# A change to a kernel

A Trainium2 kernel in raw Bass. Each change is traced through the code before it is run; then its result is given, and at the end why.

## The inputs

From the reference program:

~~~python
D_MODEL = 1024
BATCH = 1
SEQ = 256
DEPTH = 2
N_MIXERS = 2
N_A_LAYERS = (DEPTH + 1) // 2
N_B_LAYERS = DEPTH // 2
CHUNK = 128
GATE_WIDTH = D_MODEL
GATE_GROUPS = 8
GATE_GROUP_DIM = GATE_WIDTH // GATE_GROUPS
WINDOW_DILATIONS = ((128, 1), (512, 4), (2048, 16))
N_DIL_GROUPS = len(WINDOW_DILATIONS)
ATT_HEADS = 8
HEAD_DIM = 64
ATT_WIDTH = ATT_HEADS * HEAD_DIM
N_BUCKETS = 32
MAX_EXACT = N_BUCKETS // 2
REL_MAX_DISTANCE = max(w for w, _ in WINDOW_DILATIONS)
D_FF = 4 * D_MODEL
EPS = 1e-6
NEG_INF = -1e30
CHUNK_2 = 64
POOL_WINDOWS = (2, 4, 8, 16)
N_POOL_GROUPS = len(POOL_WINDOWS)
POOL_GROUP_DIM = D_MODEL // N_POOL_GROUPS
CONV_WIDTH = 3
D_FF_2 = ((8 * D_MODEL // 3 + 255) // 256) * 256
N_SUB = 3
N_MOD = 3
RMS_EPS = 1e-6
N_POOL_LAYERS = (DEPTH + 1) // 2
N_CONV_LAYERS = DEPTH // 2
_drawn_inputs = setup_inputs
def setup_inputs(seed=0):
    out = dict(first_inputs(seed))
    for name, value in second_inputs(seed + 1).items():
        if name != "x":
            out[name + "_2"] = value
    return out
def setup_inputs(seed=0):
    import zlib
    import numpy as np
    out = dict(_drawn_inputs(seed))
    spreads = {}
    factors = {'a_ln_b': 4.474}
    for name, (base, spread) in spreads.items():
        noise = np.random.default_rng([zlib.crc32(name.encode()), seed]).standard_normal(out[name].shape)
        drawn = base * np.exp(spread * noise) if base else spread * noise
        out[name] = __import__('jax').numpy.asarray(drawn.astype(out[name].dtype))
    for name, factor in factors.items():
        out[name] = (out[name] * factor).astype(out[name].dtype)
    return out
~~~

## The kernel

This version passes the check below. Parts that the changes do not touch are left out, as marked.

~~~python
from contextlib import ExitStack
import math
import numpy as np
import concourse.bass as bass
from concourse import mybir
ALU = mybir.AluOpType
ACT = mybir.ActivationFunctionType
AX_X = mybir.AxisListType.X
F32 = mybir.dt.float32
F32R = mybir.dt.float32r
P = 128
D = 1024
KT = D // P
TOKENS = 256
TT = TOKENS // P
SLAB = 2048
UPK = 4
UPN = SLAB // UPK
DOWNK = SLAB // D
RING = 5
LEAD = 3
FILL = 4
NORM_FILLS = TT * KT // FILL
EPS = 1e-6
D_FF = 4 * D
D_FF_2 = ((8 * D // 3 + 255) // 256) * 256
HALF = UPN // 2
COLS = D // 2
MLP_CHUNKS = D_FF // UPN
FFN_CHUNKS = D_FF_2 // HALF
HEADS = 8
# ... lines 32 to 37 stand in the diff
GROUPS = 8
ADA_COLS = 9 * D
ADA_UNITS = ADA_COLS // UPN
POOL_WINDOWS = (2, 4, 8, 16)
POOLS = len(POOL_WINDOWS)
CONV_W = 3
ROWS = {}
for _name, _n in (("mix", 2 * KT), ("mlp", 2 * KT), ("norm", 6 * KT), ("convw", CONV_W * KT), ("bs", GROUPS), ("c", KT)):
    ROWS[_name] = (sum(n for _, n in ROWS.values()), _n)
N_ROWS = sum(n for _, n in ROWS.values())
ADA_AT = {"mlp0": 0, "qkv": MLP_CHUNKS, "mlp1": MLP_CHUNKS + 2, "ffn0": ADA_UNITS, "ffn1": ADA_UNITS + FFN_CHUNKS - 2}
MODS = {"mlp1": (0,), "ffn0": (1, 2), "ffn1": (3,), "ffn2": (4, 5)}
MOD_FILLS = 2 * KT // FILL
# ... lines 51 to 58 stand in the diff
    longest = max(w for w, _ in WINDOWS)
    for g, (window, dil) in enumerate(WINDOWS):
        for i in range(VLEN):
            d = TOKENS - 1 - i
            if d < 0 or d % dil or d // dil > window // dil:
                m[N_BUCKETS, g, i] = NEG_INF * HD ** 0.5
# ... lines 65 to 67 left out
            m[b, g, i] = HD ** 0.5
    return m
def pool_weights():
    full = np.zeros((len(POOL_WINDOWS), TOKENS, TOKENS), np.float64)
# ... lines 72 to 75 left out
    both = np.concatenate([full[:, :P, :], full[:, P:, P:]], axis=2)
    return np.ascontiguousarray(both.transpose(1, 0, 2).astype(np.float32))
class Phase:
    def __init__(self, slab, up, tr, split, norm):
        self.slab, self.up, self.tr, self.split, self.norm = slab, up, tr, split, norm
def mid_fill(p, name, c):
    return p.tr + NORM_FILLS + TT * c + (MOD_FILLS * len(MODS.get(name, ())) if c else 0)
def plan():
    def fused(name, slabs, chunks):
        fills = NORM_FILLS + TT * chunks + MOD_FILLS * len(MODS.get(name, ()))
        return name, slabs * chunks, chunks, fills, TT * chunks, 1
    parts = [
        ("setup", 0, 0, 3, 0, 0),
        ("gate_in", 8, 4, NORM_FILLS, 0, 1),
        ("positions", 0, 0, GROUPS, 0, 0),
# ... lines 91 to 98 stand in the diff
        ("pool", 1, 0, POOLS, 0, 1),
        fused("ffn1", 3, FFN_CHUNKS),
        fused("ffn2", 3, FFN_CHUNKS),
        ("conv_in", 12, 6, NORM_FILLS, 0, 1),
        ("conv_out", 4, 0, 2 * KT, 0, 0),
# ... lines 104 to 106 left out
    at, c = {}, [0, 0, 0, 0, 0]
    for name, *n in parts:
        at[name] = Phase(*c)
# ... lines 110 to 112 left out
def build(nc, x, mix_norm_g, mlp_norm_g, final_norm_g, a_w_in, a_ln_g, a_ln_b, a_w_s, a_b_s, a_w_out,
# ... lines 114 to 116 left out
    at = plan()
    N_SLABS = at["end"].slab
    ctx = ExitStack()
    with ctx:
        def sb(name, shape, dt=F32):
            return ctx.enter_context(nc.sbuf_tensor(name, shape, dt))
        def sem(name):
            return ctx.enter_context(nc.semaphore(name))
        raw_at = -(-nc.sbuf_base // 32) * 32
        raw = sb("raw", [P, RING, SLAB])
        w_lo = nc.alloc_sbuf_tensor_at("w_lo", [P, RING, SLAB], F32R, offset=raw_at)
        w_hi = sb("w_hi", [P, RING, SLAB], F32R)
        ada_raw = sb("ada_raw", [P, 2, SLAB])
        ada_acc = sb("ada_acc", [P, ADA_COLS])
        res = sb("res", [P, TT, D])
# ... lines 132 to 145 stand in the diff
        vecT = sb("vecT", [P, N_ROWS])
        adabT = sb("adabT", [P, 2, 72])
        cond = sb("cond", [P, KT])
        sumsq = sb("sumsq", [P, TT, 2])
        msq = sb("msq", [P, TT])
# ... lines 151 to 155 left out
        den = sb("den", [P, 2 * HEADS])
        rden = sb("rden", [P, 2 * HEADS])
        nmx = sb("nmx", [P, 2 * HEADS])
# ... lines 159 to 165 left out
        ws_raw = region[:, 6144:7168].rearrange("p (g n) -> p g n", g=GROUPS)
        ws_T = region[:, 7168:8192].rearrange("p (g n) -> p g n", g=GROUPS)
        rows = region[0:N_ROWS, 8192:8320]
        rows_b = region[0:72, 8320:8576].rearrange("p (l n) -> p l n", l=2)
        tail = ADA_COLS - NG * VLEN
# ... lines 171 to 176 stand in the diff
        gF = region[:, 4096:5120]
        pool_y = region[:, 4096:6144].rearrange("p (k n) -> p k n", k=KT)
        ps_B = region[:, 6144:7168]
        pool_w = region[:, 7168:7168 + POOLS * 3 * P].rearrange("p (w n) -> p w n", w=POOLS)
        b_tok = region[:, 3072:5120].rearrange("p (t n) -> p t n", t=TT)
        uT = region[:, 5120:5120 + KT * (TOKENS + 2)].rearrange("p (k n) -> p k n", k=KT)
        conv = region[:, 7184:7184 + KT * TOKENS].rearrange("p (k n) -> p k n", k=KT)
        up_ps = ctx.enter_context(nc.psum_tensor("up_ps", [P, TT, UPN], F32))
        acc = ctx.enter_context(nc.psum_tensor("acc", [P, TT, D], F32))
        tr_ps = ctx.enter_context(nc.psum_tensor("tr_ps", [P, 2, 512], F32))
        raw_landed = [sem(f"raw_landed{i}") for i in range(RING)]
        ada_landed = [sem(f"ada_landed{i}") for i in range(2)]
        x_landed, small_landed = sem("x_landed"), sem("small_landed")
        ln_landed, mask_landed = sem("ln_landed"), sem("mask_landed")
# ... lines 191 to 197 stand in the diff
        consts_ready, ws_masked = sem("consts_ready"), sem("ws_masked")
        up0_ready, acc_ready = sem("up0_ready"), sem("acc_ready")
        tr_ready, tr_hi, tr_read = sem("tr_ready"), sem("tr_hi"), sem("tr_read")
        y_half, xT_ready = sem("y_half"), sem("xT_ready")
        res_ready, sumsq_ready, rstd_ready = ([sem(f"{n}{t}") for t in range(TT)]
                                              for n in ("res_ready", "sumsq_ready", "rstd_ready"))
        xn_ready = sem("xn_ready")
        msq_ready = sem("msq_ready")
        gelu_done, relu_done, mlp_mid = sem("gelu_done"), sem("relu_done"), sem("mlp_mid")
        var_ready, ln_rstd, vn_ready, mix_ready, gated = (sem("var_ready"), sem("ln_rstd"), sem("vn_ready"),
                                                          sem("mix_ready"), sem("gated"))
        cond_ready = sem("cond_ready")
# ... lines 210 to 216 stand in the diff
        pool_landed, sums_ready, pool_lo = sem("pool_landed"), sem("sums_ready"), sem("pool_lo")
        conv_copied, u_ready, conv_hi, conv_lo = sem("conv_copied"), sem("u_ready"), sem("conv_hi"), sem("conv_lo")
        conv_step = sem("conv_step")
        dve_step = sem("dve_step")
        block = ctx.enter_context(nc.Block())
        NORM = {n: at[n].norm for n in ("gate_in", "mlp0", "qkv", "mlp1", "final1", "ffn0", "pool", "ffn1", "ffn2",
                                        "conv_in", "ffn3", "final2")}
        XN = {n: i for i, n in enumerate(n for n in NORM if n != "final1")}
        XT = {n: i for i, n in enumerate(n for n in XN if n not in ("pool", "final2"))}
        SUBS = ["ffn0", "pool", "ffn1", "ffn2", "conv_in", "ffn3"]
        up_view = lambda r: r.rearrange("p (k n) -> p k n", k=UPK)
        down_view = lambda r: r.rearrange("p (k n) -> p k n", k=DOWNK)
        ffn_view = lambda r: r.rearrange("p (k h n) -> p k h n", k=UPK, h=2)
# ... lines 230 to 237 stand in the diff
            srcs = {"mix": mix_norm_g.rearrange("l (k p) -> (l k) p", p=P),
                    "mlp": mlp_norm_g.rearrange("l (k p) -> (l k) p", p=P),
                    "norm": norm_g_2.rearrange("l s (k p) -> (l s k) p", p=P),
                    "convw": conv_w_2.rearrange("j w (k p) -> (j w k) p", p=P),
                    "bs": a_b_s[0],
                    "c": c_2.rearrange("b (k p) -> (b k) p", p=P)}
            for name, (r0, n) in ROWS.items():
                sp.dma_start(rows[r0:r0 + n, :], srcs[name]).then_inc(small_landed, 16)
            sp.dma_start(rows_b, ada_b_2.rearrange("l (k p) -> k l p", p=P)).then_inc(small_landed, 16)
            sp.dma_start(ws_raw, a_w_s[0].rearrange("g t s -> t g s")).then_inc(ws_landed, 16)
            def load(g, src, view):
                slot = g % RING
                if g >= RING:
                    sp.wait_ge(slab_used, g - RING + 1)
                dst = view(raw[:, slot, :])
                for h in range(2):
                    if len(src.shape) == 4:
                        part = (slice(None), slice(None), h)
                    else:
                        k = src.shape[1] // 2
                        part = (slice(None), slice(h * k, (h + 1) * k))
                    sp.dma_start(dst[part], src[part]).then_inc(raw_landed[slot], 16)
            def down_src(w, row):
                return w[bass.ds(row, DOWNK * P), :].rearrange("(k p) n -> p k n", p=P)
# ... lines 262 to 265 left out
            for n, chunk in enumerate((2, 3, 0, 1)):
# ... lines 267 to 269 left out
                if n == 1:
                    sp.dma_start(ln_g, a_ln_g.to_broadcast([P, D])).then_inc(ln_landed, 16)
                    sp.dma_start(ln_b, a_ln_b.to_broadcast([P, D])).then_inc(ln_landed, 16)
                    sp.dma_start(rel[0:N_BUCKETS, :], rel_bias).then_inc(mask_landed, 16)
                    sp.dma_start(mask_sb, masks).then_inc(mask_landed, 16)
# ... lines 275 to 277 left out
            def mlp(name, layer):
# ... lines 279 to 282 left out
                def down(g, j):
                    for s in range(2):
                        load(g + s, down_src(w_down[layer], j * UPN + s * DOWNK * P), down_view)
# ... lines 286 to 290 left out
            sp.wait_ge(bias_sb_ready, 1)
            sp.dma_start(bias_rows.rearrange("(h n) -> h n", h=HEADS), bias_v).then_inc(bias_stored, 16)
            mlp("mlp0", 0)
            g0 = at["qkv"].slab
            for c in range(9):
                for s in range(2):
# ... lines 297 to 307 stand in the diff
            def gate_rows(layer):
                if layer:
                    sp.wait_ge(res_ready[1], 2 * NORM["ffn2"])
                for s in range(3):
                    sp.dma_start(gate_B[:, s, :], ada_b_2[layer:layer + 1, (3 * s + 2) * D:(3 * s + 3) * D]
                                 .to_broadcast([P, D])).then_inc(row_landed, 16)
            def ffn(name, idx, rows_of=None):
                g0 = at[name].slab
                layer, which = divmod(idx, 2)
# ... lines 317 to 328 left out
            sp.dma_start(pool_w, means).then_inc(pool_landed, 16)
            sp.dma_start(ps_B, pool_scale_2.to_broadcast([P, D])).then_inc(ps_landed, 16)
# ... lines 331 to 344 left out
            sp.dma_start(gF, final_g_2.rearrange("(a n) -> a n", a=1).to_broadcast([P, D])).then_inc(gF_landed, 16)
            for t in range(TT):
                for c in range(2):
                    sp.wait_ge(xn_ready, 4 * XN["final2"] + 2 * t + c + 1)
                    sp.dma_start(out[0, t * P:(t + 1) * P, c * COLS:(c + 1) * COLS], xn[:, t, c * COLS:(c + 1) * COLS])\
                        .then_inc(out_stored, 16)
            sp.wait_ge(out_stored, 32 * TT)
        @block.gpsimd
        def _(pool):
            nc.gpsimd.memset(flip[:, :, :], 0.0).then_inc(consts_ready, 1)
# ... lines 355 to 363 left out
            pool.wait_ge(ws_landed, 16)
            nc.gpsimd.affine_select(out=ws_raw, in_=ws_raw, compare_op=ALU.is_ge, fill=0.0, base=0,
                                    pattern=[[0, GROUPS], [-1, P]], channel_multiplier=1).then_inc(ws_masked, 1)
            def inverse_root(src, dst, ready):
                nc.gpsimd.tensor_tensor(dst, src, neg_half[:, 0:1], ALU.pow).then_inc(ready, 1)
            scaled = [0]
            def root_of(src, by, op, t, ready):
                nc.gpsimd.tensor_scalar(msq[:, t:t + 1], src, by, EPS, op, ALU.add).then_inc(msq_ready, 1)
# ... lines 372 to 388 left out
        def _(act):
            def split_hi(n):
                if n < N_SLABS:
                    slot = n % RING
                    act.wait_ge(raw_landed[slot], 32 * (n // RING + 1))
                    nc.scalar.activation(w_hi[:, slot, :], raw[:, slot, :], ACT.Copy).then_inc(hi_ready, 1)
            def ahead(g):
                split_hi(g + LEAD)
            def hi_part(dst, tr):
                act.wait_ge(tr_ready, tr + 1)
                src = tr_ps[:, tr % 2, 0:dst.shape[1] * P].rearrange("p (f n) -> p f n", n=P)
                nc.scalar.activation(dst, src, ACT.Copy).then_inc(tr_hi, 1)
            def squares(n, t):
                for c in range(2):
# ... lines 403 to 407 left out
                    nc.scalar.activation(xn[:, t, cols], res[:, t, cols], ACT.Square, scale=D ** -0.5,
                                         accum_out=sumsq[:, t, c:c + 1]).then_inc(sumsq_ready[t], 1)
            def norm_out(name, t, gain_of):
                for b in range(KT // FILL):
                    fill = at[name].tr + (KT // FILL) * t + b
                    act.wait_ge(tr_ready, fill + 1)
                    for q in range(FILL):
                        k = b * FILL + q
                        scale, bias = gain_of(k)
                        dst, src = xn[:, t, k * P:(k + 1) * P], tr_ps[:, fill % 2, q * P:(q + 1) * P]
# ... lines 418 to 452 left out
            c0 = ROWS["c"][0]
# ... lines 454 to 459 left out
            for c in range(4):
                ahead(g)
                dst = (g_v, g_u)[c // 2]
# ... lines 463 to 477 left out
            def mlp(name):
# ... lines 479 to 481 left out
                def hidden(c, t, g):
# ... lines 483 to 486 left out
                    nc.scalar.activation(pre[:, t, :], up_ps[:, t, :], ACT.Relu).then_inc(relu_done, 1)
                    act.wait_ge(relu_done, 2 * (m0 + c) + t + 1)
                    nc.scalar.activation(mid[:, t, :], pre[:, t, :], ACT.Square).then_inc(mlp_mid, 1)
# ... lines 490 to 520 left out
            stage = [mid, pre, xn]
            for c in range(6):
                g = p.slab + 2 * c
                ahead(g)
                for t in range(TT):
# ... lines 526 to 529 left out
                    nc.scalar.activation(stage[c % 3][:, t, 0:UPN], up_ps[:, t, :], ACT.Copy).then_inc(qkv_copied, 1)
                ahead(g + 1)
            for b in range(3):
                g = p.slab + 12 + 2 * b
                if b < 2:
                    load_ada(ADA_AT["qkv"] + b, 0)
                ahead(g)
                for t in range(TT):
# ... lines 538 to 540 left out
                        act.wait_ge(slab_used, g + 2)
                    act.wait_ge(bias_stored, 16)
                    nc.scalar.activation(v_tok[:, t, b * UPN:(b + 1) * UPN], up_ps[:, t, :], ACT.Copy)\
                        .then_inc(qkv_copied, 1)
                if b < 2:
# ... lines 546 to 577 stand in the diff
                s = sub % 3
                return lambda k: (gain[:, s, k:k + 1], mod[:, s, k:k + 1])
            def ffn(name):
                p = at[name]
                unit0 = ADA_AT.get(name)
                def gates(c, t, g):
# ... lines 584 to 587 left out
                    nc.scalar.activation(pre[:, t, 0:HALF], up_ps[:, t, 0:HALF], ACT.Silu).then_inc(silu_done, 1)
# ... lines 589 to 617 left out
            for q in range(POOLS):
                fill = at["pool"].tr + q
                act.wait_ge(tr_ready, fill + 1)
# ... lines 621 to 625 left out
                a.then_inc(tr_read, 1)
# ... lines 627 to 634 left out
            for c in range(6):
                ahead(g)
                if c // 2 != 1:
                    dst = xn if c < 2 else b_tok
# ... lines 639 to 645 left out
                if c == 4:
                    for k in range(KT):
                        act.wait_ge(tr_ready, at["conv_out"].tr + k + 1)
                        nc.scalar.activation(uT[:, k, CONV_W - 1:], tr_ps[:, (at["conv_out"].tr + k) % 2, 0:TOKENS],
                                             ACT.Copy).then_inc(tr_read, 1)
# ... lines 651 to 653 left out
            for k in range(0, KT, 2):
                act.wait_ge(tr_read, at["conv_out"].tr + KT + k + 2)
                nc.scalar.activation(xT_hi[:, k:k + 2, :], conv[:, k:k + 2, :], ACT.Copy).then_inc(conv_hi, 1)
# ... lines 657 to 662 left out
        def _(dve):
            steps = [0]
            def own(ins):
                ins.then_inc(dve_step, 1)
                steps[0] += 1
                dve.wait_ge(dve_step, steps[0])
# ... lines 669 to 674 left out
            def ahead(g):
                split_lo(g + LEAD)
            def lo_part(hi, lo, tr, h):
                dve.wait_ge(tr_hi, h + 1)
                src = tr_ps[:, tr % 2, 0:lo.shape[1] * P].rearrange("p (f n) -> p f n", n=P)
                nc.vector.tensor_tensor(lo, src, hi.bitcast(F32), ALU.subtract).then_inc(tr_read, 1)
# ... lines 681 to 686 left out
            def norm_split(name, t, ks=range(0, KT, 2)):
                for k in ks:
# ... lines 689 to 693 left out
                    src = xn[:, t, k * P:(k + 2) * P].rearrange("p (k n) -> p k n", n=P)
                    hi, lo = xT_hi[:, k:k + 2, t * P:(t + 1) * P], xT_lo[:, k:k + 2, t * P:(t + 1) * P]
# ... lines 696 to 722 left out
            def ada(u, s):
                col = (u % ADA_UNITS) * UPN
                dst = ada_acc[:, col:col + UPN]
                dve.wait_ge(ada_landed[s], 16 * (u + 1))
                for q in range(UPK):
                    k = s * UPK + q
                    src = ada_raw[:, s, q * UPN:(q + 1) * UPN]
# ... lines 730 to 752 left out
            def residual(g, product, gate=None, sub=None):
                def products(t, c):
# ... lines 755 to 761 left out
                    src = acc[:, t, cols]
                    if gate is not None:
                        own(nc.vector.scalar_tensor_tensor(out=xn[:, t, cols], in0=src, scalar=gate,
                                                           in1=gate_B[:, sub % 3, cols], op0=ALU.mult, op1=ALU.mult))
                        src = xn[:, t, cols]
# ... lines 767 to 780 left out
            for c in range(4):
                ahead(g)
                if c == 1:
                    p = at["positions"]
                    for q in range(GROUPS):
                        dve.wait_ge(tr_ready, p.tr + q + 1)
                        nc.vector.tensor_copy(ws_T[:, q, :], tr_ps[:, (p.tr + q) % 2, 0:P]).then_inc(tr_read, 1)
# ... lines 788 to 801 left out
                if c == 2:
                    dve.wait_ge(ln_landed, 32)
                    for t in range(TT):
# ... lines 805 to 808 left out
                        nc.vector.tensor_tensor(g_v[:, t, :], g_v[:, t, :], ln_b, ALU.add).then_inc(vn_ready, 1)
# ... lines 810 to 821 left out
            for n in range(NORM_FILLS):
                t, b = divmod(n, KT // FILL)
                tiles = (slice(None), slice(b * FILL, (b + 1) * FILL), slice(t * P, (t + 1) * P))
# ... lines 825 to 828 left out
            def mlp(name):
# ... lines 830 to 832 left out
                def transposed(c):
                    for t in range(TT):
                        tiles = (slice(None), slice(None), slice(t * P, (t + 1) * P))
# ... lines 836 to 858 left out
            tr0 = p.tr + NORM_FILLS
            for c in range(6):
                g = p.slab + 2 * c
                ahead(g)
                for n in ((), (c - 1,), (c - 1, c))[c % 3]:
                    for t in range(TT):
                        tr = tr0 + TT * n + t
                        dve.wait_ge(tr_ready, tr + 1)
                        nc.vector.tensor_copy(qkT[:, 4 * n:4 * n + 4, t * P:(t + 1) * P],
                                              tr_ps[:, tr % 2, :].rearrange("p (f n) -> p f n", n=P))\
                            .then_inc(tr_read, 1)
                ahead(g + 1)
            for b in range(3):
                g = p.slab + 12 + 2 * b
                ahead(g)
                if b < 2:
# ... lines 875 to 913 stand in the diff
                dve.wait_ge(rstd_ready[t], NORM[name] + 1)
                for c in range(2):
                    cols = slice(c * COLS, (c + 1) * COLS)
                    nc.vector.scalar_tensor_tensor(out=dst[:, t, cols], in0=res[:, t, cols], scalar=rstd[:, t:t + 1],
                                                   in1=gF[:, cols], op0=ALU.mult, op1=ALU.mult).then_inc(ready, 1)
            def gate(sub):
# ... lines 920 to 923 left out
                a = nc.vector.tensor_tensor(gate_B[:, s, :], acc[:, half, :], gate_B[:, s, :], ALU.add)
# ... lines 925 to 929 left out
            def ffn(name, sub, carried=None):
# ... lines 931 to 934 left out
                def gated_mid(c, t):
                    dve.wait_ge(silu_done, 2 * (f0 + c) + t + 1)
                    nc.vector.tensor_tensor(mid[:, t, 0:HALF], pre[:, t, 0:HALF], up_ps[:, t, HALF:UPN],
                                            ALU.mult).then_inc(ffn_mid, 1)
                def transposed(c, f=0):
                    for t in range(TT):
                        tiles = (slice(None), slice(f, f + 2), slice(t * P, (t + 1) * P))
# ... lines 942 to 987 left out
            for q in range(POOLS):
                dve.wait_ge(tr_read, at["pool"].tr + q + 1)
# ... lines 990 to 1009 left out
            for c in range(6):
# ... lines 1011 to 1021 left out
                if c == 4:
                    w0 = ROWS["convw"][0]
                    for j in reversed(range(CONV_W)):
                        for k in range(KT):
                            tap = vecT[:, w0 + KT * j + k:w0 + KT * j + k + 1]
                            if j == CONV_W - 1:
                                dve.wait_ge(tr_read, q.tr + k + 1)
# ... lines 1029 to 1039 left out
            def conv_split(k):
                dve.wait_ge(conv_hi, k // 2 + 1)
                nc.vector.tensor_tensor(xT_lo[:, k:k + 2, :], conv[:, k:k + 2, :], xT_hi[:, k:k + 2, :].bitcast(F32),
                                        ALU.subtract).then_inc(conv_lo, 1)
            for k in range(KT):
                tr = q.tr + KT + k
                dve.wait_ge(tr_ready, tr + 1)
                nc.vector.tensor_tensor(conv[:, k, :], conv[:, k, :], tr_ps[:, tr % 2, 0:TOKENS], ALU.mult)\
                    .then_inc(tr_read, 1)
# ... lines 1049 to 1063 left out
        def _(pe):
            def mm(dst, a, b, start=False, stop=False):
                return nc.tensor.matmul(dst, a, b, start=start, stop=stop, skip_group_check=True)
# ... lines 1067 to 1101 left out
            def down_halves(g, t, hi, lo, k0, between=None):
                for c in range(2):
                    if c and between is not None:
                        between()
                    last = down_tile(g, t, hi, lo, k0, False, (c,), True)
                    if (t, c) != (TT - 1, 1):
                        last.then_inc(acc_ready, 1)
                return last
            def down_slab(g, hi, lo, k0, start, ready=None):
                pe.wait_ge(lo_ready, g + 1)
                for t in range(TT):
                    if ready is not None:
# ... lines 1114 to 1130 stand in the diff
                if tr >= 2:
                    pe.wait_ge(tr_read, tr - 1)
                return tr_ps[:, tr % 2, :]
            def turn(src, t, f0, n, tr, order=ident):
# ... lines 1135 to 1144 stand in the diff
                for t in range(TT):
                    last = nc.tensor.transpose(dst[:, t * P:(t + 1) * P], src[:, t, f * P:(f + 1) * P], ident)
                last.then_inc(tr_ready, 1)
            def turn_norm(name, t):
                for b in range(KT // FILL):
                    pe.wait_ge(xn_ready, 4 * XN[name] + 2 * t + b + 1)
                    if (t, b) == (0, 0):
                        pe.wait_ge(tr_read, at[name].tr)
                    turn(xn, t, b * FILL, FILL, at[name].tr + (KT // FILL) * t + b)
            def first_chunk(name, turned=True):
                g = at[name].slab
# ... lines 1156 to 1168 left out
            for n, src in ((0, rows), (1, rows_b[:, 0, :]), (2, rows_b[:, 1, :])):
                if n >= 2:
                    pe.wait_ge(tr_read, n - 1)
                w = src.shape[0]
                nc.tensor.transpose(tr_ps[:, n % 2, 0:w], src, ident[0:w, 0:w]).then_inc(tr_ready, 1)
            g = at["gate_in"].slab
            first_chunk("gate_in", turned=False)
            for c in range(1, 4):
                up_chunk(g + 2 * c, free=(gelu_done, 2 * (c - 1) + 1))
                if c == 1:
                    p = at["positions"]
                    pe.wait_ge(ws_masked, 1)
                    pe.wait_ge(tr_read, p.tr)
                    for q in range(GROUPS):
                        nc.tensor.transpose(bank(p.tr + q)[:, 0:P], ws_raw[:, q, :], ident).then_inc(tr_ready, 1)
                    pe.wait_ge(mask_landed, 32)
                    for n in range(NG):
                        c0 = n * VLEN
                        while c0 < (n + 1) * VLEN:
# ... lines 1188 to 1190 left out
                            c0 = c1
# ... lines 1192 to 1207 left out
            def modulation(name, sub, half):
                fill = mid_fill(at[name], name, 0) + TT + MOD_FILLS * MODS[name].index(sub)
                pe.wait_ge(ada_step, 8 * ((sub // 3) * ADA_UNITS + 6 * (sub % 3) + 4))
                for q in range(half * MOD_FILLS // 2, (half + 1) * MOD_FILLS // 2):
                    dst = bank(fill + q)
# ... lines 1213 to 1215 left out
                    last.then_inc(tr_ready, 1)
            def mlp(name, after, early=True):
# ... lines 1218 to 1223 left out
                def between(s, t):
# ... lines 1225 to 1244 left out
                down_tile(gb + 3, 0, hT_hi, hT_lo, 2, False)
                turn_mid(c, 0)
                down_tile(gb + 3, 1, hT_hi, hT_lo, 2, False).then_inc(slab_used, 1)
                turn_mid(c, 1)
                down_last(gb + 4, hT_hi, hT_lo, 0, False, (mid_fill(p, name, c), 1),
                          (lambda: turn_norm(after, 0)) if early else None)
                if not early:
                    turn_norm(after, 0)
            mlp("mlp0", "qkv")
            p = at["qkv"]
            stage = [mid, pre, xn]
            tr0 = p.tr + NORM_FILLS
# ... lines 1257 to 1263 stand in the diff
                    if c == 0:
                        first_chunk("qkv")
                    else:
                        up_chunk(p.slab + 2 * c, free=(qkv_copied, 2 * (c - 1) + 1))
                    if b:
                        qk_turn(b - 1, i)
                qk_turn(2, i)
            for b in range(3):
                up_chunk(p.slab + 12 + 2 * b, free=(qkv_copied, 2 * (6 + b - 1) + 1))
# ... lines 1273 to 1325 stand in the diff
                pe.wait_ge(ada_step, 8 * ((sub // 3) * ADA_UNITS + 6 * s + 6))
                for c in range(2):
                    n = (3 * s + 2) * D + c * 512
                    last = mm(acc[:, GATE_HALF[sub], c * 512:(c + 1) * 512], ones[:, :], ada_acc[:, n:n + 512],
                              start=True, stop=True)
                last.then_inc(gate_ps_ready, 1)
            def ffn(name, after):
                p = at[name]
                f0 = FFN_AT[name] * FFN_CHUNKS
                g = p.slab
# ... lines 1336 to 1339 left out
                def between(s, t):
# ... lines 1341 to 1365 left out
                ready = mid_fill(p, name, c - 1)
# ... lines 1367 to 1371 left out
                pe.wait_ge(tr_read, ready + 3)
                down_halves(gb + 3, 0, hT_hi, hT_lo, 2)
                down_tile(gb + 2, 1, hT_hi, hT_lo, 0, False).then_inc(slab_used, 1)
                pe.wait_ge(tr_read, ready + 4)
                down_halves(gb + 3, 1, hT_hi, hT_lo, 2,
                            (lambda: turn_norm(after, 0)) if after in XT else None).then_inc(slab_used, 1)
# ... lines 1378 to 1380 left out
            for q in range(POOLS):
                dst = up_ps[:, q // 2, (q % 2) * TOKENS:(q % 2 + 1) * TOKENS]
# ... lines 1383 to 1386 left out
            pe.wait_ge(xn_ready, 4 * XN["pool"] + 4)
            for q in range(POOLS):
                dst = bank(p.tr + q)
                for f in range(2):
                    tiles = [xn[:, t, (2 * q + f) * P:(2 * q + f + 1) * P] for t in range(TT)]
                    c0 = f * TOKENS
# ... lines 1393 to 1395 left out
                last.then_inc(tr_ready, 1)
            pe.wait_ge(lo_ready, p.slab + 1)
# ... lines 1398 to 1439 left out
def kernel(**inputs):
# ... lines 1441 to 1449 left out
    bias_rows = nc.dram_tensor("bias_rows", (HEADS * NG * VLEN,), F32).ap()
# ... lines 1451 to 1455 left out
~~~

## The check

Each version is built for the chip and then run in the instruction-level simulator with its race detector on. The run must end, and the outputs must be finite and agree with the reference within bounds. A version can fail by a data race, a semaphore race, a deadlock, NaN or inf, wrong values, a read of memory that it has not written, or a refusal by the build. The simulator fills memory that was never written with NaN and refuses most reads of bytes that still belong to an earlier tile.

## Change 1, to the kernel above

~~~diff
--- before.py
+++ after.py
@@ -32,6 +32,9 @@
 HD = 64
 WINDOWS = ((128, 1), (512, 4), (2048, 16))
 NG = len(WINDOWS)
+PAIRS = HEADS // 2
+ITEMS = 4 * PAIRS
+GROUP_AT = ((0, 1, 2), (2, 0, 1))
 N_BUCKETS = 32
 VLEN = 3 * P
 NEG_INF = -1e30
@@ -51,8 +54,9 @@
 GATES = {"ffn0": (0, 1), "ffn1": (2,), "ffn2": (3, 4), "ffn3": (5,)}
 GATE_HALF = {sub: n for subs in GATES.values() for n, sub in enumerate(subs)}
 FFN_AT = {"ffn0": 0, "ffn1": 1, "ffn2": 2, "ffn3": 3}
-def tr_of(u):
-    return 3 * (u // 2) + u % 2
+def attn_fill(i):
+    p, r = divmod(i, 4)
+    return 6 * p + (0, 1, 2, 4)[r]
 def bucket_masks():
     m = np.zeros((N_BUCKETS + 1, NG, VLEN), np.float32)
     exact = N_BUCKETS // 2
@@ -91,8 +95,8 @@
         ("gate_out", 4, 0, NORM_FILLS, NORM_FILLS, 0),
         fused("mlp0", 4, MLP_CHUNKS),
         ("qkv", 18, 9, NORM_FILLS + 6 * TT, 0, 1),
-        ("attn", 0, 0, 3 * HEADS, 0, 0),
-        ("attn_out", 2, 0, TT, TT, 0),
+        ("attn", 0, 0, 6 * PAIRS, 0, 0),
+        ("attn_out", 2, 0, 0, 0, 0),
         fused("mlp1", 4, MLP_CHUNKS),
         ("final1", 0, 0, 0, 0, 1),
         fused("ffn0", 3, FFN_CHUNKS),
@@ -132,14 +136,12 @@
         xn = sb("xn", [P, TT, D])
         xT_at = -(-nc.sbuf_base // 32) * 32
         xT_hi = sb("xT_hi", [P, KT, TOKENS], F32R)
-        o_tok = nc.alloc_sbuf_tensor_at("o_tok", [P, TT, HEADS * HD], F32, offset=xT_at)
         xT_lo = sb("xT_lo", [P, KT, TOKENS], F32R)
+        probs_n = nc.alloc_sbuf_tensor_at("probs_n", [P, 2 * KT * TOKENS], F32, offset=xT_at)
         mid = sb("mid", [P, TT, UPN])
         pre = sb("pre", [P, TT, UPN])
-        hT_at = -(-nc.sbuf_base // 32) * 32
         hT_hi = sb("hT_hi", [P, 4, TOKENS], F32R)
         hT_lo = sb("hT_lo", [P, 4, TOKENS], F32R)
-        bias_t = nc.alloc_sbuf_tensor_at("bias_t", [P, 2, NG, TOKENS], F32, offset=hT_at)
         flip = sb("flip", [P, 2, P])
         ident = flip[:, 1, :]
         ones = sb("ones", [P, P])
@@ -171,6 +173,7 @@
         rel = ada_acc[0:N_BUCKETS + 1, tail - NG * HEADS:tail]
         mask_sb = ada_acc[0:N_BUCKETS + 1, tail:ADA_COLS].rearrange("p (g n) -> p g n", g=NG)
         bias_v = ada_acc[0:HEADS, tail:ADA_COLS]
+        bias_t = ada_acc[:, 5 * D:8 * D].rearrange("p (b e g n) -> p b e g n", b=2, e=2, g=NG)
         qkT = region[:, 0:6144].rearrange("p (f n) -> p f n", f=24)
         v_tok = region[:, 6144:9216].rearrange("p (t n) -> p t n", t=TT)
         gate_B = region[:, 0:3072].rearrange("p (s n) -> p s n", s=3)
@@ -191,7 +194,7 @@
         bias_stored = sem("bias_stored")
         bias_landed = [sem(f"bias_landed{i}") for i in range(2)]
         row_landed, gF_landed, ps_landed = sem("row_landed"), sem("gF_landed"), sem("ps_landed")
-        ws_landed, o_ready = sem("ws_landed"), sem("o_ready")
+        ws_landed = sem("ws_landed")
         out_stored = sem("out_stored")
         hi_ready, lo_ready, slab_used = sem("hi_ready"), sem("lo_ready"), sem("slab_used")
         ada_step = sem("ada_step")
@@ -210,7 +213,8 @@
         bias_ps_ready, bias_sb_ready = sem("bias_ps_ready"), sem("bias_sb_ready")
         qkv_copied = sem("qkv_copied")
         score_ready, logit_ready, prob_ready = sem("score_ready"), sem("logit_ready"), sem("prob_ready")
-        pv_ready = sem("pv_ready")
+        norm_ready, bank_shared = sem("norm_ready"), sem("bank_shared")
+        pv_ready, o_hi, o_lo = sem("pv_ready"), sem("o_hi"), sem("o_lo")
         silu_done, ffn_mid = sem("silu_done"), sem("ffn_mid")
         mod_ready = sem("mod_ready")
         gate_ps_ready, gate_ready = sem("gate_ps_ready"), sem("gate_ready")
@@ -230,8 +234,26 @@
         def up_src(w, s, col):
             return w[s * 512:(s + 1) * 512, bass.ds(col, UPN)].rearrange("(k p) n -> p k n", p=P)
         def load_bias(eng, h):
-            skew = bass.AP(tensor=bias_rows.tensor, offset=h * NG * VLEN, ap=[[1, P], [VLEN, NG], [1, TOKENS]])
-            eng.dma_start(bias_t[:, h % 2], skew).then_inc(bias_landed[h % 2], 16)
+            e, b = h % 2, h // 2 % 2
+            for j, n, count in (((0, 0, NG),), ((0, 2, 1), (1, 0, 2)))[e]:
+                skew = bass.AP(tensor=bias_rows.tensor, offset=(h * NG + n) * VLEN, ap=[[1, P], [VLEN, count], [1, TOKENS]])
+                eng.dma_start(bias_t[:, b, e, j:j + count], skew).then_inc(bias_landed[b], 16)
+        def item(i):
+            p, r = divmod(i, 4)
+            return p, r // 2, r % 2
+        def logits_of(t, e):
+            src = xn[:, e, 0:NG * TOKENS] if t else mid[:, :, :].rearrange("p t n -> p (t n)")[:, e * NG * P:(e + 1) * NG * P]
+            return src.rearrange("p (g n) -> p g n", g=NG)
+        def probs_of(t, e):
+            c0 = (0, 2 * NG * P)[t] + e * NG * P * (t + 1)
+            return probs_n[:, c0:c0 + NG * P * (t + 1)]
+        def turned_of(p, e, k):
+            flat = ada_raw[:, p % 2, :]
+            if k == 0:
+                return flat[:, e * NG * TOKENS:(e + 1) * NG * TOKENS].rearrange("p (g n) -> p g n", g=NG)
+            if e == 0:
+                return flat[:, 2 * NG * TOKENS:2 * NG * TOKENS + NG * P].rearrange("p (g n) -> p g n", g=NG)
+            return pre[:, p % 2, 0:NG * P].rearrange("p (g n) -> p g n", g=NG)
         @block.sync
         def _(sp):
             sp.dma_start(res[:, :, :], x.rearrange("b (t p) n -> p (b t) n", p=P)).then_inc(x_landed, 16)
@@ -297,11 +319,12 @@
                     load(g0 + 2 * c + s, up_src(b_w_qkv[0], s, c * UPN), up_view)
             sp.wait_ge(bias_stored, 16)
             g = at["attn_out"].slab
-            load(g, down_src(b_w_out[0], 0), down_view)
-            sp.wait_ge(xn_ready, 4 * XN["qkv"] + 4)
-            for h in range(2):
+            for s in range(2):
+                load(g + s, down_src(b_w_out[0], s * DOWNK * P), down_view)
+            for h in range(HEADS):
+                if h >= 4 and h % 2 == 0:
+                    sp.wait_ge(logit_ready, 2 * h - 4)
                 load_bias(sp, h)
-            load(g + 1, down_src(b_w_out[0], DOWNK * P), down_view)
             mlp("mlp1", 1)
             sp.wait_ge(xn_ready, 4 * XN["mlp1"] + 4)
             sp.dma_start(gF, final_norm_g.rearrange("(a n) -> a n", a=1).to_broadcast([P, D])).then_inc(gF_landed, 16)
@@ -546,32 +569,39 @@
                     load_ada(ADA_AT["qkv"] + b, 1)
                     ahead(g + 1)
             p = at["attn"]
-            def probs(u):
-                t = u % 2
-                act.wait_ge(logit_ready, u + 1)
-                pt = xn[:, t, 0:NG * P * (t + 1)]
-                nc.scalar.activation(pt, pt, ACT.Exp, bias=nmx[:, u:u + 1], scale=-1.0, accum_out=den[:, u:u + 1])\
+            def probs(i):
+                pair, t, e = item(i)
+                act.wait_ge(logit_ready, i + 1)
+                pt = logits_of(t, e)[:, :, 0:P * (t + 1)]
+                nc.scalar.activation(pt, pt, ACT.Exp, bias=nmx[:, i:i + 1], scale=-1.0, accum_out=den[:, i:i + 1])\
                     .then_inc(prob_ready, 1)
-                if t == 1 and u // 2 + 2 < HEADS:
-                    load_bias(act, u // 2 + 2)
-            def copy_probs(u):
-                for a in range(1 + u % 2):
-                    tr = p.tr + tr_of(u) + a
+            def copy_probs(i):
+                pair, t, e = item(i)
+                if (t, e) == (0, 0) and pair >= 2:
+                    act.wait_ge(pv_ready, pair - 1)
+                for k in range(t + 1):
+                    tr = p.tr + attn_fill(i) + k
                     act.wait_ge(tr_ready, tr + 1)
-                    if a == 0 and u >= 2:
-                        act.wait_ge(pv_ready, u - 1)
-                    nc.scalar.activation((mid, pre)[u % 2][:, :, :].rearrange("p t n -> p (t n)")[:, a * 384:(a + 1) * 384],
-                                         tr_ps[:, tr % 2, 0:384], ACT.Copy).then_inc(tr_read, 1)
-            for u in range(2 * HEADS):
-                probs(u)
-                if u == 1:
+                    dst = turned_of(pair, e, k)
+                    if k == 0:
+                        dst = dst[:, :, t * P:(t + 1) * P]
+                    nc.scalar.activation(dst, tr_ps[:, tr % 2, 0:NG * P].rearrange("p (g n) -> p g n", g=NG), ACT.Copy)\
+                        .then_inc(tr_read, 1)
+            def out_hi(pair):
+                act.wait_ge(pv_ready, pair + 1)
+                nc.scalar.activation(hT_hi[:, pair, :], up_ps[:, 1, 0:TOKENS], ACT.Copy).then_inc(o_hi, 1)
+            act.wait_ge(ada_step, 8 * (ADA_AT["qkv"] + 2))
+            for i in range(ITEMS):
+                probs(i)
+                if i >= 2:
+                    copy_probs(i - 2)
+                if i > 4 and i % 4 == 3:
+                    out_hi(i // 4 - 1)
+                if i == ITEMS - 4:
                     ahead(at["attn"].slab - 1)
-                if u >= 1:
-                    copy_probs(u - 1)
-            copy_probs(2 * HEADS - 1)
-            p = at["attn_out"]
-            for t in range(TT):
-                hi_part(hT_hi[:, :, t * P:(t + 1) * P], p.tr + t)
+            copy_probs(ITEMS - 2)
+            copy_probs(ITEMS - 1)
+            out_hi(PAIRS - 1)
             enter("mlp1", lambda k: vec("mlp", KT + k), [last("mlp1") - 1], [last("mlp1")])
             mlp("mlp1")
             def affine(sub):
@@ -875,39 +905,44 @@
                     ada(ADA_AT["qkv"] + b, 0)
                     ahead(g + 1)
                     ada(ADA_AT["qkv"] + b, 1)
-            def logits(u):
-                h, t = divmod(u, 2)
+            def logits(i):
+                pair, t, e = item(i)
                 nk = P * (t + 1)
-                dve.wait_ge(score_ready, u + 1)
-                if t == 0:
-                    dve.wait_ge(bias_landed[h % 2], 16 * (h // 2 + 1))
-                if u >= 2:
-                    dve.wait_ge(tr_ready, at["attn"].tr + tr_of(u - 1))
-                dst = xn[:, t, 0:NG * nk].rearrange("p (g n) -> p g n", g=NG)
+                if e == 0:
+                    dve.wait_ge(score_ready, i // 2 + 1)
+                if (t, e) == (0, 0):
+                    dve.wait_ge(bias_landed[pair % 2], 48 * (pair // 2 + 1))
+                if t:
+                    src = acc[:, :, :].rearrange("p t n -> p (t n)")[:, e * NG * TOKENS:(e + 1) * NG * TOKENS]
+                else:
+                    src = (up_ps[:, 0, 0:NG * P], acc[:, 1, COLS:COLS + NG * P])[e]
                 nc.vector.tensor_tensor_reduce(
-                    out=dst, in0=acc[:, t, 0:NG * TOKENS].rearrange("p (g n) -> p g n", g=NG)[:, :, 0:nk],
-                    in1=bias_t[:, h % 2, :, TOKENS - nk:TOKENS], scale=-HD ** -0.5, scalar=-NEG_INF, op0=ALU.add,
-                    op1=ALU.min, accum_out=nmx[:, u:u + 1]).then_inc(logit_ready, 1)
-            def attended(u):
-                h, t = divmod(u, 2)
-                dve.wait_ge(prob_ready, u + 1)
-                own(nc.vector.reciprocal(rden[:, u:u + 1], den[:, u:u + 1]))
-                dve.wait_ge(pv_ready, u + 1)
-                c0 = (h % 4) * P + (h % 2) * HD
-                nc.vector.tensor_scalar(o_tok[:, t, h * HD:(h + 1) * HD], up_ps[:, t, c0:c0 + HD],
-                                        rden[:, u:u + 1], None, ALU.mult).then_inc(o_ready, 1)
-            for u in range(2 * HEADS):
-                logits(u)
-                if u == 2:
-                    ahead(at["attn"].slab - 1)
-                if u >= 2:
-                    attended(u - 2)
-            attended(2 * HEADS - 2)
-            attended(2 * HEADS - 1)
-            p = at["attn_out"]
-            for t in range(TT):
-                tiles = (slice(None), slice(None), slice(t * P, (t + 1) * P))
-                lo_part(hT_hi[tiles], hT_lo[tiles], p.tr + t, p.split + t)
+                    out=logits_of(t, e)[:, :, 0:nk], in0=src.rearrange("p (g n) -> p g n", g=NG),
+                    in1=bias_t[:, pair % 2, e, :, TOKENS - nk:TOKENS], scale=-HD ** -0.5, scalar=-NEG_INF, op0=ALU.add,
+                    op1=ALU.min, accum_out=nmx[:, i:i + 1]).then_inc(logit_ready, 1)
+            def normalise(i):
+                pair, t, e = item(i)
+                dve.wait_ge(prob_ready, i + 1)
+                own(nc.vector.reciprocal(rden[:, i:i + 1], den[:, i:i + 1]))
+                if i >= 4:
+                    dve.wait_ge(tr_ready, at["attn"].tr + attn_fill(i - 4) + t + 1)
+                src = logits_of(t, e)[:, :, 0:P * (t + 1)]
+                nc.vector.tensor_scalar(probs_of(t, e).rearrange("p (g n) -> p g n", g=NG), src, rden[:, i:i + 1], None,
+                                        ALU.mult).then_inc(norm_ready, 1)
+            def out_lo(pair):
+                dve.wait_ge(o_hi, pair + 1)
+                nc.vector.tensor_tensor(hT_lo[:, pair, :], up_ps[:, 1, 0:TOKENS], hT_hi[:, pair, :].bitcast(F32), ALU.subtract)\
+                    .then_inc(o_lo, 1)
+            logits(0)
+            logits(1)
+            for i in range(ITEMS):
+                if i + 2 < ITEMS:
+                    logits(i + 2)
+                normalise(i)
+                if i > 4 and i % 4 == 3:
+                    out_lo(i // 4 - 1)
+            ahead(at["attn"].slab - 1)
+            out_lo(PAIRS - 1)
             enter("mlp1", residual(last("mlp1"), 2), [last("mlp1") - 1], [last("mlp1")])
             mlp("mlp1")
             def final(name, dst, t, ready):
@@ -1114,17 +1149,21 @@
                         pe.wait_ge(tr_read, ready[0] + (t + 1) * ready[1])
                     last = down_tile(g, t, hi, lo, k0, start)
                 last.then_inc(slab_used, 1)
-            def down_last(g, hi, lo, k0, start, ready=None, between=None):
+            def down_last(g, hi, lo, k0, start, ready=None, between=None, pairs=False):
                 for t in range(TT):
                     if ready is not None:
                         pe.wait_ge(tr_read, ready[0] + (t + 1) * ready[1])
                     if t == 0:
                         pe.wait_ge(lo_ready, g + 1)
+                        if pairs:
+                            pe.wait_ge(o_lo, PAIRS // 2)
                     last = down_tile(g, t, hi, lo, k0, start)
                     if t == 1:
                         last.then_inc(slab_used, 1)
                     else:
                         pe.wait_ge(lo_ready, g + 2)
+                        if pairs:
+                            pe.wait_ge(o_lo, PAIRS)
                     last = down_halves(g + 1, t, hi, lo, k0 + 2, between if t else None)
                 last.then_inc(slab_used, 1)
             def bank(tr):
@@ -1135,10 +1174,7 @@
                 dst = bank(tr)
                 for q in range(n):
                     tile = src[:, t, (f0 + q) * P:(f0 + q + 1) * P]
-                    if order is ident:
-                        last = nc.tensor.transpose(dst[:, q * P:(q + 1) * P], tile, ident)
-                    else:
-                        last = mm(dst[:, q * P:(q + 1) * P], tile, order, start=True, stop=True)
+                    last = nc.tensor.transpose(dst[:, q * P:(q + 1) * P], tile, order)
                 last.then_inc(tr_ready, 1)
             def turn_tokens(src, f, tr):
                 dst = bank(tr)
@@ -1257,7 +1293,7 @@
             def qk_turn(n, i):
                 pe.wait_ge(qkv_copied, 2 * n + 2 + 6 * i)
                 for t in range(TT):
-                    turn(stage[n], t, 0, 4, tr0 + TT * (n + 3 * i) + t, order=flip[:, i, :])
+                    turn(stage[n], t, 0, 4, tr0 + TT * (n + 3 * i) + t, flip[:, i, :])
             for i in range(2):
                 for b in range(3):
                     c = 3 * i + b
@@ -1273,53 +1309,59 @@
             p = at["attn"]
             pe.wait_ge(tr_read, p.tr)
             pe.wait_ge(qkv_copied, 18)
-            def scores(u):
-                h, t = divmod(u, 2)
-                rows_h = slice((h % 2) * HD, (h % 2 + 1) * HD)
-                if u >= 2:
-                    pe.wait_ge(logit_ready, u - 1)
-                for n in range(NG):
-                    last = mm(acc[:, t, n * TOKENS:n * TOKENS + P * (t + 1)],
-                              qkT[rows_h, 4 * n + h // 2, t * P:(t + 1) * P],
-                              qkT[rows_h, 12 + 4 * n + h // 2, 0:P * (t + 1)], start=True, stop=True)
+            def scores(s):
+                pair, t = divmod(s, 2)
+                if s >= 2:
+                    pe.wait_ge(logit_ready, 2 * s - 2)
+                nk = P * (t + 1)
+                for j in range(NG):
+                    for e in range(2):
+                        rows_h = slice(e * HD, (e + 1) * HD)
+                        n = GROUP_AT[e][j]
+                        if t:
+                            dst = acc[:, :, :].rearrange("p t n -> p (t n)")[:, (e * NG + j) * nk:(e * NG + j + 1) * nk]
+                        else:
+                            dst = (up_ps[:, 0, j * nk:(j + 1) * nk], acc[:, 1, COLS + j * nk:COLS + (j + 1) * nk])[e]
+                        if (t, j, e) == (1, 2, 0):
+                            pe.wait_ge(bank_shared, pair + 1)
+                        last = mm(dst, qkT[rows_h, 4 * n + pair, t * P:(t + 1) * P], qkT[rows_h, 12 + 4 * n + pair, 0:nk],
+                                  start=True, stop=True)
+                        if (t, j, e) == (1, 0, 1):
+                            last.then_inc(bank_shared, 1)
                 last.then_inc(score_ready, 1)
-            def turn_probs(u):
-                t = u % 2
-                pe.wait_ge(prob_ready, u + 1)
-                for a in range(1 + t):
-                    tr = p.tr + tr_of(u) + a
-                    pe.wait_ge(tr_read, tr - 1)
-                    for q in range(3):
-                        m = 3 * a + q
-                        last = nc.tensor.transpose(tr_ps[:, tr % 2, q * P:(q + 1) * P],
-                                                   xn[:, t, m * P:(m + 1) * P], ident)
+            def turn_probs(i):
+                pair, t, e = item(i)
+                pe.wait_ge(norm_ready, i + 1)
+                src = probs_of(t, e).rearrange("p (g k n) -> p g k n", g=NG, n=P)
+                for k in range(t + 1):
+                    tr = p.tr + attn_fill(i) + k
+                    dst = bank(tr)
+                    for j in range(NG):
+                        last = nc.tensor.transpose(dst[:, j * P:(j + 1) * P], src[:, j, k, :], flip[:, 0, :])
                     last.then_inc(tr_ready, 1)
-            def attend(u):
-                h, t = divmod(u, 2)
-                pe.wait_ge(tr_read, p.tr + tr_of(u + 1))
-                if u >= 2:
-                    pe.wait_ge(o_ready, u - 1)
-                blocks = [(n, k) for n in range(NG) for k in range(t + 1)]
-                src = (mid, pre)[u % 2][:, :, :].rearrange("p t n -> p (t n)")
-                for m, (n, k) in enumerate(blocks):
-                    last = mm(up_ps[:, t, (h % 4) * P:(h % 4 + 1) * P], src[:, m * P:(m + 1) * P],
-                              v_tok[:, k, n * UPN + (h // 2) * P:n * UPN + (h // 2 + 1) * P],
-                              start=(m == 0), stop=(m == len(blocks) - 1))
+            def attend(pair):
+                pe.wait_ge(tr_read, p.tr + 6 * (pair + 1))
+                if pair:
+                    pe.wait_ge(o_lo, pair)
+                for j in range(NG):
+                    for k in range(TT):
+                        for e in range(2):
+                            n = GROUP_AT[e][j]
+                            c0 = n * UPN + (2 * pair + e) * HD
+                            last = mm(up_ps[e * HD:(e + 1) * HD, 1, k * P:TOKENS], v_tok[:, k, c0:c0 + HD],
+                                      turned_of(pair, e, k)[:, j, :], start=(j == 0 and k == 0), stop=(j == NG - 1 and k == 1))
                 last.then_inc(pv_ready, 1)
             scores(0)
             scores(1)
-            turn_probs(0)
-            for u in range(2 * HEADS):
-                if u + 2 < 2 * HEADS:
-                    scores(u + 2)
-                if u + 1 < 2 * HEADS:
-                    turn_probs(u + 1)
-                attend(u)
+            for i in range(ITEMS):
+                turn_probs(i)
+                if i % 2 and i // 2 + 2 < 2 * PAIRS:
+                    scores(i // 2 + 2)
+                if i > 4 and i % 4 == 2:
+                    attend(i // 4 - 1)
+            attend(PAIRS - 1)
             p = at["attn_out"]
-            pe.wait_ge(o_ready, 2 * HEADS)
-            for t in range(TT):
-                turn(o_tok, t, 0, 4, p.tr + t, order=flip[:, 0, :])
-            down_last(p.slab, hT_hi, hT_lo, 0, True, (p.tr, 1), lambda: turn_norm("mlp1", 0))
+            down_last(p.slab, hT_hi, hT_lo, 0, True, between=lambda: turn_norm("mlp1", 0), pairs=True)
             mlp("mlp1", "ffn0", False)
             def gate(sub):
                 s = sub % 3
~~~

### Trace

1. Hunks in order.
- Constants `PAIRS`=4, `ITEMS`=16, `GROUP_AT`; `attn_fill` replaces `tr_of`.
- Plan: attn keeps 24 fills; attn_out has 0 fills and 0 splits.
- `o_tok` removed; `probs_n` aliases `xT_hi`/`xT_lo`; `bias_t` moves to `ada_acc[5120:8192]`.
- Semaphores: `o_ready` out; `norm_ready`, `bank_shared`, `o_hi`, `o_lo` in.
- Views `logits_of` (mid, xn), `probs_of`, `turned_of` (ada_raw, pre); `load_bias` splits for odd heads.
- SP: both attn_out slabs first, then all bias loads; the `xn_ready` wait goes.
- ACT, DVE: new item loops.
- PE: `down_last(pairs)`, `transpose` with `flip`, new `scores`, `turn_probs`, `attend`.

2. Does `bias_t` collide with other users of `ada_acc`? Its size is 2·2·3·256 = 3072 = 8192−5120. `tail` = 9216−1152 = 8064, so `rel` (8040–8064) and `mask_sb`/`bias_v` (from 8064) overlap it. `sp.wait_ge(bias_stored, 16)` precedes the loads. That store follows `bias_sb_ready`, which comes after the mask products (producer left out). Ada units 0–9 end at column 5120. Units 10–17 are written by DVE in mlp1, after `normalise(15)` waited on `prob_ready` 16, which follows `logit_ready` 16. The first-term write of `ada` is left out. The dropped `xn_ready` wait guarded the hT alias, which no longer exists.

3. Bias counts. An even head issues one DMA and an odd head two: 48 per pair, matching `48 * (pair // 2 + 1)`. h=4 waits `logit_ready` 4 (items 0–3, the readers of b=0); h=6 waits 8. New increments therefore arrive only after the wait for 48 has passed. For e=1, slot 0 takes n=2 and slots 1–2 take n=0,1, equal to `GROUP_AT[1]`.

4. Slab order. Slab attn+1 waits `slab_used` attn−3, a qkv slab, independent of attention. `ahead(attn.slab - 1)` at ACT i=12 needs the first mlp1 slab, which SP issues after `logit_ready` 8. No cycle arises.

5. Score banks. Call the acc banks A0–A3.
- t=0: e=0 goes to `up_ps[:,0]`, e=1 to A3 (flat 1536–1920).
- t=1: e=0 goes to A0, A0, A1 low; e=1 to A1 high, A2, A2.

The Trainium skill, PSUM — Partial Sum Buffer, warns that different row tiles must not write one bank together. Only A1 is shared: (j=0,e=1) increments `bank_shared` and (j=2,e=0) waits for `pair + 1`. Each matmul is its own group within one bank. `scores(2)` waits `logit_ready` 2, `scores(3)` 4 and `scores(7)` 12, which covers both DVE readers of step s−2. `score_ready` sits on the last matmul; the Trainium skill, TensorE: Matmul & The Clock Gate, states that matmuls end in program order. `qkv_copied` 18 frees both `up_ps` banks before `scores(0)`.

6. Logit buffer reuse. Item i overwrites the buffer that `normalise(i-4)` read. `logits(4)` waits `score_ready` 3; `scores(2)` is issued after `turn_probs(1)` waited `norm_ready` 2, covering items 0 and 1. `logits(6)` waits 4; `scores(3)` follows `norm_ready` 4. Earlier PE reads of mid, pre and xn as stages end before `pe.wait_ge(tr_read, p.tr)`, ahead of the first score.

7. `probs_n`. Offsets are 0, 384, 768 and 1536, ending at 2304 of 4096 floats, and `normalise` writes each range under that name before `turn_probs` waits `norm_ready` i+1. The qkv matmuls reading xT finished before `qkv_copied` 18. Rewrite check: i=4 waits `tr_ready` p.tr+1 (fill 0), i=6 p.tr+4 (fills 2,3), i=15 p.tr+18 (item 11, fills 16,17). All exact.

8. `turned_of`. It uses 0–1920 of the 2048 columns in an `ada_raw` slot. `ada_step` 80 covers units 0–9, at 8 per unit as in the PE waits. `copy_probs(8)` waits `pv_ready` 1, meaning `attend(0)` has released slot 0; item 12 waits 2. `attend(pair)` waits for 6(pair+1) reads. The k=0 block gets columns 0:128 from t=0 and 128:256 from t=1, so it is fully written. Later ada loads stand after `out_hi(3)`, which waited `pv_ready` 4; `load_ada` itself is left out.

9. `attend`. Outputs lie at partitions 0–63 and 64–127 of `up_ps[:,1]`, separate quadrants, so the two `start=True` matmuls clear separate bits. k=0 writes columns 0:256 with start; k=1 adds onto 128:256, where the bits are set. Shapes: lhsT [128,64], rhs [128,256] or [128,128]. ACT reads after `pv_ready`, DVE after `o_hi`, and PE rewrites after `o_lo` pair, so one engine holds the bank at a time. Partition e·64+d of tile `pair` is feature pair·128+e·64+d, the row order of `b_w_out`. `down_last` waits `o_lo` 2 for tiles 0–1 and 4 for tiles 2–3; its acc writes follow `norm_ready` 16.

10. Token order. q passes through `flip[:,0]`, so partition p is token 128t+127−p. The bias index is p+col+256−nk, giving d = 255−p−col for t=1 and 127−p−col for t=0, which is query minus key in both. `turn_probs` multiplies by the same flip and restores natural query order. The TensorE page gives the transpose as `in.T @ identity`, under which a permutation operand yields the product of the removed `mm`. Input and output are both fp32. Whether the builder restricts that operand, the Trainium skill does not say.

11. Can the three loops lock?
- `turn_probs(2)`, fill 3, needs copy(1) at ACT i=3, after probs(3); `logits(3)` is at DVE i=1.
- `turn_probs(3)` needs copy(2) at ACT i=4; `logits(4)` needs `scores(2)`, already issued after turn 1.
- `turn_probs(6)` needs `normalise(6)`, behind `logits(8)`, which needs `scores(4)` after turn 5; turn 5 needs copy(3) at ACT i=5. Its fill 9 needs copy(5), which ACT i=7 issues before `out_hi(0)`. `attend(0)` then runs and releases `out_hi(0)`.
- `turn_probs(7)` needs copy(6) at ACT i=8, with `logits(8)` done.
- At the end, turn 14 (fill 21) needs copy(13) at ACT i=15, before `out_hi(2)`; turn 15 needs copy(14), just after the loop; `attend(3)` needs `o_lo` 3, issued at DVE i=15.

Every wait has an earlier producer. Totals come to 24 `tr_ready` and 24 `tr_read`, matching the plan, and the removed `hi_part`/`lo_part` match split 0.

12. Weighing. No fault follows from the printed lines. The riskiest new access is the pair of row-tile writes into A1, closed by `pe.wait_ge(bank_shared, pair + 1)`. The remaining doubt is the treatment of `flip` as the transpose operand and of the partition-64 fp32 output. The version is expected to pass.

Verdict before the run: it passes the check (chance of passing: 77 in 100).

### Result

The version passed the check. It also gave the right result on a Trainium2 chip.

## Why change 1 passed

A near version failed with a data race:

~~~text
PsumBankConflict: PSUM bank conflict (core 0): PE WRITE(acc) and the earlier PE WRITE(acc) both use PSUM bank 3, partitions 0-31, and nothing orders them: the earlier instruction is PE instruction #1704 and engine PE is only synchronized with PE instructions through #1696. PSUM collision: two Tensor Engine matmuls from different row tiles (stationary operands at SBUF partitions 64 and 0, tiling mode 64x128) write the same PSUM bank quadrant (partitions 0-127 and 0-127) without ordering. The PE array runs different row tiles of one tiling mode concurrently; on trn2 this is NRT error 1004 (PSUM_COLLISION) at 4 or more fp32 columns per matmul and silently wrong sums at 1-2 columns.
[cut]
~~~

From that version to this one:

~~~diff
--- before.py
+++ after.py
@@ -214,5 +214,5 @@
         qkv_copied = sem("qkv_copied")
         score_ready, logit_ready, prob_ready = sem("score_ready"), sem("logit_ready"), sem("prob_ready")
-        norm_ready = sem("norm_ready")
+        norm_ready, bank_shared = sem("norm_ready"), sem("bank_shared")
         pv_ready, o_hi, o_lo = sem("pv_ready"), sem("o_hi"), sem("o_lo")
         silu_done, ffn_mid = sem("silu_done"), sem("ffn_mid")
@@ -1323,6 +1323,10 @@
                         else:
                             dst = (up_ps[:, 0, j * nk:(j + 1) * nk], acc[:, 1, COLS + j * nk:COLS + (j + 1) * nk])[e]
+                        if (t, j, e) == (1, 2, 0):
+                            pe.wait_ge(bank_shared, pair + 1)
                         last = mm(dst, qkT[rows_h, 4 * n + pair, t * P:(t + 1) * P], qkT[rows_h, 12 + 4 * n + pair, 0:nk],
                                   start=True, stop=True)
+                        if (t, j, e) == (1, 0, 1):
+                            last.then_inc(bank_shared, 1)
                 last.then_inc(score_ready, 1)
             def turn_probs(i):
~~~

The exposed place is the t=1 score block. Six results of 256 columns fill three banks of `acc`. With e=0 they take flat columns 0–768 and with e=1 columns 768–1536, so the bank holding columns 512–1024 receives one matmul from each head: (j=0, e=1) and (j=2, e=0). Their stationary operands start at `qkT` partitions 64 and 0, which are different row tiles.

The Trainium skill, PSUM — Partial Sum Buffer, states that different row tiles cannot access one bank at the same time and that software must synchronise them. The message agrees: the array runs them concurrently, so queue order is no protection.

The passing version puts `last.then_inc(bank_shared, 1)` on the (1, 0, 1) matmul and `pe.wait_ge(bank_shared, pair + 1)` before (1, 2, 0). The increment fires on completion, so the second write starts after the first has landed.

The near version lacks exactly these lines. Its message names two PE writes of `acc`, the stationary operands at partitions 64 and 0, and instruction #1704 not yet covered by any wait. Bank 3 is likely the second bank of `acc`, behind the two of `up_ps`.

The kernel before the change needed no such guard within a step, since each `scores(u)` used one `rows_h` for all three matmuls.

The trace in hindsight. Step 5 decided it: it mapped the six t=1 results to banks, found the one bank shared inside a step and closed it with `bank_shared`.

Step 5's "Only A1 is shared" holds within a step. Across steps, A0 and `up_ps[:, 0]` take only e=0 scores, A2 and A3 only e=1 scores, and `attend` writes `up_ps[:, 1]`. The next e=1 write into A1 stands behind the `logit_ready` wait in `scores`, so no further unordered pair arises.

Steps 2 and 8 rested on left-out lines: the producer of `bias_sb_ready`, the first write of `ada`, `load_ada` and the 8 increments per unit. The build and the chip run settle step 12's doubts about `flip` as transpose operand and the partition-64 output.

To carry over. When a change interleaves matmuls whose stationary operands start at different SBUF partitions, map every output to its PSUM bank. Check that two row tiles of one tiling mode landing in one bank quadrant are separated by a wait that covers the first matmul's completion, or by an explicit drain.
